# A change to a kernel

A Trainium2 kernel in raw Bass. Each change is traced through the code before it is run; then its result is given, and at the end why.

## The inputs

From the reference program:

~~~python
D_MODEL = 1024
BATCH = 1
SEQ = 1024
DEPTH = 1
DEC_BATCH = 8
DEC_SEQ = 8
PAST_LEN = 2048
PAGE_SIZE = 128
N_HEADS = 8
HEAD_DIM = 64
N_KV_HEADS = 2
GROUP = N_HEADS // N_KV_HEADS
ATTN_WIDTH = N_HEADS * HEAD_DIM
KV_WIDTH = N_KV_HEADS * HEAD_DIM
WINDOW = 128
BLOCK = WINDOW
POOL_WIDTH = D_MODEL // 2
POOL_WINDOWS = (2, 4, 8, 16)
N_POOL_GROUPS = len(POOL_WINDOWS)
POOL_GROUP_WIDTH = POOL_WIDTH // N_POOL_GROUPS
POOL_STATE = max(POOL_WINDOWS) - 1
D_FF = 4 * D_MODEL
N_BUCKETS = 32
MAX_DISTANCE = 128
RMS_EPS = 1e-6
NEG_INF = -1e30
IN_WIDTH = ATTN_WIDTH + 2 * KV_WIDTH + POOL_WIDTH + 2 * D_MODEL
SPLITS = (ATTN_WIDTH, ATTN_WIDTH + KV_WIDTH, ATTN_WIDTH + 2 * KV_WIDTH,
          ATTN_WIDTH + 2 * KV_WIDTH + POOL_WIDTH,
          ATTN_WIDTH + 2 * KV_WIDTH + POOL_WIDTH + D_MODEL)
kernel_name = "hybrid_swa_sink_pool_gated_decode_step"
_drawn_inputs = setup_inputs
def setup_inputs(seed: int = 0) -> dict:
    key = jax.random.key(seed)
    ks = jax.random.split(key, 24)
    nrm = lambda k, shape, s: jax.random.normal(k, shape, jnp.float32) * s
    n_pages = PAST_LEN // PAGE_SIZE
    del n_pages
    return {
        "x_prompt": nrm(ks[0], (BATCH, SEQ, D_MODEL), 1.0),
        "x_sample": nrm(ks[1], (DEC_BATCH, DEC_SEQ, D_MODEL), 1.0),
        "cache_k_win": nrm(ks[2], (DEPTH, DEC_BATCH, WINDOW, N_KV_HEADS, HEAD_DIM), 1.0),
        "cache_v_win": nrm(ks[3], (DEPTH, DEC_BATCH, WINDOW, N_KV_HEADS, HEAD_DIM), 1.0),
        "state_pool": nrm(ks[4], (DEPTH, DEC_BATCH, POOL_STATE, POOL_WIDTH), 1.0),
        "norm_pre_mix": 1.0 + nrm(ks[5], (DEPTH, D_MODEL), 0.05),
        "norm_post_mix": 1.0 + nrm(ks[6], (DEPTH, D_MODEL), 0.05),
        "norm_pre_mlp": 1.0 + nrm(ks[7], (DEPTH, D_MODEL), 0.05),
        "norm_post_mlp": 1.0 + nrm(ks[8], (DEPTH, D_MODEL), 0.05),
        "w_in": nrm(ks[9], (DEPTH, D_MODEL, IN_WIDTH), D_MODEL ** -0.5),
        "b_in": nrm(ks[10], (DEPTH, IN_WIDTH), 0.02),
        "attn_sinks": nrm(ks[11], (DEPTH, N_HEADS), 0.5),
        "rel_bias_table": nrm(ks[12], (N_BUCKETS, N_HEADS), 0.5),
        "w_attn_up": nrm(ks[13], (DEPTH, ATTN_WIDTH, D_MODEL), ATTN_WIDTH ** -0.5),
        "w_pool_grp": nrm(ks[14], (DEPTH, N_POOL_GROUPS, POOL_GROUP_WIDTH, POOL_GROUP_WIDTH), POOL_GROUP_WIDTH ** -0.5),
        "pool_scale": 1.0 + nrm(ks[15], (DEPTH, POOL_WIDTH), 0.1),
        "w_pool_up": nrm(ks[16], (DEPTH, POOL_WIDTH, D_MODEL), POOL_WIDTH ** -0.5),
        "w_out": nrm(ks[17], (DEPTH, D_MODEL, D_MODEL), D_MODEL ** -0.5),
        "w_mlp_up": nrm(ks[18], (DEPTH, D_MODEL, D_FF), D_MODEL ** -0.5),
        "w_mlp_down": nrm(ks[19], (DEPTH, D_FF, D_MODEL), D_FF ** -0.5),
    }
def setup_inputs(seed=0):
    import zlib
    import numpy as np
    out = dict(_drawn_inputs(seed))
    spreads = {}
    factors = {'b_in': 2.69, 'attn_sinks': 8.0}
    for name, (base, spread) in spreads.items():
        noise = np.random.default_rng([zlib.crc32(name.encode()), seed]).standard_normal(out[name].shape)
        drawn = base * np.exp(spread * noise) if base else spread * noise
        out[name] = __import__('jax').numpy.asarray(drawn.astype(out[name].dtype))
    for name, factor in factors.items():
        out[name] = (out[name] * factor).astype(out[name].dtype)
    return out
~~~

## The kernel

This version passes the check below. Parts that the changes do not touch are left out, as marked.

~~~python
import math
from contextlib import ExitStack
import numpy as np
import concourse.bass as bass
from concourse import mybir
D = 1024
SEQ = 1024
NB_DEC, T_DEC = 8, 8
SROWS = NB_DEC * T_DEC
ROWS = SEQ + SROWS
P = 128
KD = D // P
HEADS, HD, KVH = 8, 64, 2
GRP = HEADS // KVH
KVW = KVH * HD
AW = HEADS * HD
WIN = 128
PW = D // 2
PT_ = PW // P
PSTATE = 15
# ... lines 21 to 26 left out
CH = [(0, 384), (384, 384), (768, ROWS - 768)]
NC_ = len(CH)
NBLK = SEQ // P
# ... lines 30 to 35 left out
SCALE = HD ** -0.5
U_K, U_V, U_Q, U_UP = 0, 1, 2, 6
# ... lines 38 to 44 left out
G_D = G_GATE0 + 3 * PT_
# ... lines 46 to 60 left out
def g_in(n, c):
    return 3 * c + n if n <= U_Q else 3 * n + c
# ... lines 63 to 68 left out
def group_reader(g):
    if g < 3 * (U_Q + 1):
# ... lines 71 to 90 left out
A_UNITS = 4 * GRP + 1
A_STEPS = A_UNITS + 2
FILL = NC_ * (U_D - U_Q - 1)
assert FILL == A_STEPS + 2
def filler(i):
    return U_Q + 1 + i // NC_, i % NC_
def build(nc, I, O):
# ... lines 98 to 100 left out
    with ctx:
        T = ROWS * 4
        def at(name, shape, off, dt=f32):
            return nc.alloc_sbuf_tensor_at(name, shape, dt, offset=16512 + off)
        XN, R16, R24, R32 = 0, 16 * T, 24 * T, 32 * T
        A1 = R16 + 19584
        A2 = R32 + 18432
        A3 = 40 * T
        CON = A3 + 8704
        RING = CON + 5472
        xn = at("xn", [P, 2, KD, ROWS], XN, f32r)
        xrow = at("xrow", [P, NBLK, D], R24)
        xrow_s = at("xrow_s", [SROWS, D], A2 + 5120)
        xsq = at("xsq", [P, D], A2)
        rs = at("rs", [P, RT], A2 + 4608)
        ss = at("ss", [P, RT], RING - 64)
        brow = at("brow", [HEADS, 2, FY], R16)
        onehot = at("onehot", [BUCKETS, 2, P], R16 + 3072)
        table = at("table", [BUCKETS, HEADS], R16 + 4096)
# ... lines 120 to 126 stand in the diff
        bias_s = at("bias_s", [P, KVH, KXW + 1], A1 + 12288)
# ... lines 128 to 134 stand in the diff
        kf = at("kf", [P, WIN + SROWS], R32 + 3 * T + 4096)
        vlast = at("vlast", [P, KVW], R32 + 3 * T + 4096)
        vf = at("vf", [P, WIN], R32 + 3 * T + 4864)
        vd_at = [A1 + 8192 + 512 * i for i in range(4)] + [A2 + 15744, R32 + 3 * T + 4864, A3 + 7008]
        vd = [None] + [at(f"vd{b + 1}", [P, KVW], vd_at[b]) for b in range(NBLK - 1)]
        pr = at("pr", [P, 2, 4, 2 * WIN], A2)
        pt = at("pt", [P, 8, P], A2 + 8192)
        pool_s = [at(f"pool_s{i}", [P, 399], A2 + 12288 + 1600 * i) for i in range(2)]
        inv_cnt = at("inv_cnt", [P, PT_, 16], A2 + 15488)
        kxT = at("kxT", [P, NB_DEC, KXW], A3)
        qs = at("qs", [P, NB_DEC, GRP, T_DEC], A3 + 4352)
        src_s = at("src_s", [32, KVH, KXW + 1], A3 + 5376)
        perm_s = at("perm_s", [32, P], A3 + 6496)
        kout = at("kout", [P, 2, KVW], A3 + 7520)
        vcache = at("vcache", [P, NB_DEC, KVW], CON + 1312)
        stout = at("stout", [P, 2, PW], CON + 1312)
        zz = at("zz", [P, 2, PT_, ROWS], R32, f32r)
        sga = at("sga", [P, ROWS], A3)
        sgp = at("sgp", [P, ROWS], A3 + T)
        mix = at("mix", [P, KD, ROWS], R16)
        wo = at("wo", [P, KD, 2, D], R24, f32r)
        xr = at("xr", [P, 2, D], R16)
        h = at("h", [P, 3, D], R16 + 8192)
        n2 = at("n2", [P, 2, D], R16 + 20480)
        g1 = at("g1", [P, D], R16 + 28672)
        rstat = at("rstat", [P, 4, RT], R16 + 34304)
        fold = at("fold", [P, SROWS], R16 + 34464, f32r)
# ... lines 162 to 166 left out
        xf = at("xf", [P, 2, KD, ROWS], XN)
# ... lines 168 to 174 left out
        fo = at("fo", [P, 8, 512], R16)
        fs = at("fs", [P, 2, N_PAIR, 2, SROWS], RING + 8192, f32r)
        wu = at("wu", [P, 2, 2, D], R16 + 16384, f32r)
        slot_at = [RING, R16 + 24576, R16 + 16384, R24 + 65536] + [R24 + 8192 * i for i in range(4)]
# ... lines 179 to 214 left out
        freed = {"A": sem("freed_by_scalar"), "D": sem("freed_by_vector")}
# ... lines 216 to 224 left out
        v_t, v_r, vn_r, ko_r, kf_r, in_hi = (sem(n) for n in ("v_t", "v_r", "vn_r", "ko_r", "kf_r", "in_hi"))
# ... lines 226 to 261 left out
        def slot(n):
# ... lines 263 to 268 left out
            if n == U_Q:
                s, i = wq, 0
            return s[:, i, 0, :], s[:, i, 1, :]
        def slot_free(n):
            if n <= U_Q:
                return 0
            if n <= U_Q + 2:
                return unit_end({U_Q + 1: U_V, U_Q + 2: U_K}[n])
# ... lines 277 to 282 left out
        def lanes(r):
            return slice(0, P if r < NBLK else SROWS)
        def pair(r):
            return slice(2 * (r % 3), 2 * (r % 3) + 2)
        def two(a):
            return a.rearrange("p (a n) -> p a n", a=2)
        def cs(c):
            return slice(CH[c][0], CH[c][0] + CH[c][1])
        def vcol(n):
            return {U_K: GRP, U_V: GRP + 1}.get(n, n - U_Q if n < U_UP else n)
        MX, MM, NM, DD, ES, LL, RR = range(7)
        def up_tile(w):
            return (wr, tw)[w] if w < N_PLAIN else wu
        def up_operand(w, t, part):
            return up_tile(w)[:, 1 - t, part, :]
        def slot_of(s):
            return s % 4 if s < N_LAST else 4 + s - N_LAST
        def plain_bank(w, i):
            return (6, 7, 3, 2)[i] if w else i
        def sum_ready(p, w):
            return w + 1 if p == 3 else N_PAIR + 2 * w + p - 3 if p < 6 else 3 * N_PAIR + w + 1
        def down_bank(p, j):
# ... lines 305 to 310 stand in the diff
            return (0, WIN) if u % 4 == 0 and x % 2 == 0 else (0, 2 * WIN)
        def scores(x):
            return ps[:, 2 + x // 2, (x % 2) * 2 * WIN:(x % 2 + 1) * 2 * WIN]
        def o_place(u, part):
            if u < A_UNITS - 1:
                c0 = 2 * (u % 4) * P
                return qo[:, part, u // 4, c0:c0 + 2 * P], ps[:, 6, 0:2 * P]
            dst = qo[:, part, :, SEQ:ROWS].rearrange("p i (b t) -> p i b t", t=T_DEC)
            src = ps[:, 6, 0:2 * P].rearrange("p (b i t) -> p i b t", b=NB_DEC, i=GRP)
            return dst, src
        @block.sync
        def _(sp):
            def unit(n, s):
                sp.dma_start(raw[:, s, :], I["weights"][n]).then_inc(raw_in[s], 16)
            def x_load(r):
# ... lines 326 to 332 left out
            unit(U_K, 0)
# ... lines 334 to 443 left out
        def _(pool):
# ... lines 445 to 464 left out
            pool.dma_start(bias[:, :, :], bass.AP(tensor=bias_dram.tensor, offset=FY,
                           ap=[[1, P], [2 * FY, HEADS], [1, 2 * WIN]])).then_inc(rev_in, 16)
            for i in range(GRP):
                pool.dma_start(src_s[T_DEC * i:T_DEC * (i + 1), :, 0:KXW], bass.AP(
                    tensor=bias_dram.tensor, offset=2 * FY * i + WIN - T_DEC,
                    ap=[[1, T_DEC], [2 * FY * GRP, KVH], [1, KXW]])).then_inc(src_in, 16)
            pool.dma_start(ups[:, :, :, 0:PSTATE], packed(O_STATE, P, PT_, NB_DEC, PSTATE)).then_inc(st_in, 16)
# ... lines 472 to 474 left out
            pool.dma_start(inv_cnt[:, :, :].rearrange("p t n -> p (t n)"),
                           I["inv_count"].to_broadcast([P, PT_ * 16])).then_inc(late_in, 16)
            for src, dst in (("cache_k_win", "k_win_sample"), ("cache_v_win", "v_win_sample")):
                pool.dma_start(O[dst][0, :, 0:WIN - T_DEC].rearrange("b s g d -> b (s g d)"),
                               I[src][0, :, T_DEC:WIN].rearrange("b s g d -> b (s g d)")).then_inc(moved_out, 16)
            pool.dma_start(O["pool_state_sample"][0, :, 0:PSTATE - T_DEC].rearrange("b s n -> b (s n)"),
                           I["state_pool"][0, :, T_DEC:PSTATE].rearrange("b s n -> b (s n)")).then_inc(moved_out, 16)
            pool.wait_ge(ko_r, 2)
            pool.memset(upp[:, :, 0:PSTATE], 0.0).then_inc(pads, 1)
# ... lines 484 to 496 left out
            def window(src, scratch, w, width, at_col):
                span, cur, n, i = 1, src, width + w - 1, 0
                base = at_col - (w - 1)
                while span < w:
                    n -= span
                    chained(pool.tensor_tensor(scratch[i % 2](0, n), cur(base + span, n), cur(base, n), ALU.add))
# ... lines 503 to 507 left out
            EXT = PSTATE + T_DEC
# ... lines 509 to 511 left out
            for t in range(PT_):
                w = 2 ** (t + 1)
                for c, (c0, width) in enumerate(CH):
                    width = min(width, SEQ - c0)
                    pool.wait_ge(freed["A"], FREED[g_in(U_UP + t, c)][1])
                    s = window(lambda a, n: upp[:, t, a:a + n], row, w, width, PSTATE + c0)
                    first = 16 if c0 == 0 else 0
                    if first:
                        chained(pool.tensor_tensor(s(0, first), s(0, first), inv_cnt[:, t, :], ALU.mult))
                    chained(pool.tensor_scalar(s(first, width - first), s(first, width - first), 1.0 / w, None, ALU.mult))
                    chained(pool.tensor_tensor(upp[:, t, c0:c0 + width], s(0, width),
                                               upp[:, t, PSTATE + c0:PSTATE + c0 + width], ALU.subtract))
                chained(pool.tensor_copy(tails[:, t, 0:PSTATE], upp[:, t, SEQ:SEQ + PSTATE]))
                chained(pool.tensor_copy(tails[:, t, PSTATE:].rearrange("p (b s) -> p b s", s=T_DEC),
                                         ups[:, t, :, PSTATE:]))
                s = window(lambda a, n: ups[:, t, :, a:a + n], per_seq, w, T_DEC, PSTATE)
                chained(pool.tensor_scalar(s(0, T_DEC), s(0, T_DEC), 1.0 / w, None, ALU.mult))
                x = ups[:, t, :, PSTATE:]
                chained(pool.tensor_tensor(x, s(0, T_DEC), x, ALU.subtract))
                pool.sem_inc(pooled, 1)
            pool.wait_ge(st_or, 2)
            pool.dma_start(O["pool_state_prompt"][0, 0], stout[0:PSTATE, 0, :]).then_inc(state_out, 16)
            pool.dma_start(O["pool_state_sample"][0, :, PSTATE - T_DEC:PSTATE],
                           stout[0:SROWS, 1, :]).then_inc(state_out, 16)
            def gain(dst, i):
                pool.dma_start(dst[:, :], packed(O_GAIN + i * D, 1, D).to_broadcast([P, D])).then_inc(g_bc[i], 16)
# ... lines 538 to 556 left out
            for j in range(4):
                pool.wait_ge(ev_d, 10 + j + 1)
                c = c_row(part_c, j)
                pool.tensor_tensor(c, c_row(part_a, j), c, ALU.add).then_inc(ev_p, 1)
            for j in range(4):
                pool.wait_ge(ev_d, 14 + j + 1)
                c = c_row(part_d, j)
                pool.tensor_tensor(c, c_row(part_a, j), c, ALU.add).then_inc(ev_p, 1)
# ... lines 565 to 568 left out
        def _(act):
# ... lines 570 to 574 left out
            def x_stats(r):
# ... lines 576 to 581 left out
                act.activation(rs[0:n, r:r + 1], ss[0:n, r:r + 1], ACT.Sqrt, bias=eps[0:n], scale=1.0 / D).then_inc(x_sd, 1)
# ... lines 583 to 592 left out
            def in_group(n, c):
                g = g_in(n, c)
                c0, w = CH[c]
# ... lines 596 to 598 left out
                if n == U_V:
                    m = min(w, SEQ - c0)
                    one = act.activation(vT[:, c0:c0 + m].rearrange("p (b n) -> p b n", n=P)[:, :, ::-1],
                                         src[:, 0:m].rearrange("p (b n) -> p b n", n=P), ACT.Identity, bias=b)
                    if w > m:
                        act.activation(vT[:, SEQ:], src[:, m:w], ACT.Identity, bias=b)
                        one = act.activation(vf[:, :], src[:, m - WIN:m], ACT.Identity, bias=b)
                    one.then_inc(freed["A"], 1)
                elif n >= U_UP:
                    t = n - U_UP
                    np_ = min(w, SEQ - c0)
                    one = act.activation(upp[:, t, PSTATE + c0:PSTATE + c0 + np_], src[:, 0:np_], ACT.Identity, bias=b)
                    if w > np_:
                        one = act.activation(ups[:, t, :, PSTATE:],
# ... lines 613 to 620 stand in the diff
            act.wait_ge(x_sd, 1)
            x_stats(0)
            x_stats(1)
            x_stats(2)
            x_high(0)
            split(U_K)
            x_high(1)
            x_high_by_halves(2)
            x_stats(3)
            split(U_V)
            x_stats(4)
            act.wait_ge(vec_in, 16)
            in_group(U_K, 0)
            x_high(3)
            x_stats(5)
            split(U_Q)
# ... lines 637 to 640 left out
            in_group(U_Q, 0)
            x_stats(7)
            x_stats(8)
            in_group(U_K, 1)
# ... lines 645 to 648 left out
            in_group(U_Q, 1)
            in_group(U_K, 2)
            in_group(U_V, 2)
            split(U_Q + 1)
            in_group(U_Q, 2)
# ... lines 654 to 660 left out
            split(U_Q + 2)
            for s in range(A_STEPS):
# ... lines 663 to 670 left out
                if u < A_UNITS:
                    act.wait_ge(stats, u + 1)
                    act.activation(stat[:, ES, u % 4, :], stat[:, DD, u % 4, :], ACT.Exp, scale=SCALE)
                    for x in range(4):
                        k0, kw = keys(u, x)
                        p_ = pr[:, u % 2, x, k0:k0 + kw]
                        one = act.activation(p_, p_, ACT.Exp, bias=stat[:, NM, u % 4, x:x + 1], scale=SCALE,
                                             accum_out=stat[:, LL, u % 4, x:x + 1])
                    one.then_inc(expd, 1)
# ... lines 680 to 686 left out
                if 0 <= u < A_UNITS:
                    act.wait_ge(pv, u + 1)
                    dst, src = o_place(u, 0)
                    act.activation(dst, src, ACT.Copy).then_inc(o_hi, 1)
            in_group(*filler(FILL - 1))
            def gate(j, x, c):
# ... lines 693 to 696 left out
                act.activation((sga, sgp)[x][:, cs(c)], ps[:, bank_of(g), 0:CH[c][1]], ACT.Sigmoid,
                               bias=vec[:, 10 + KD * x + j:11 + KD * x + j]).then_inc(freed["A"], 1)
# ... lines 699 to 705 left out
            act.activation(stout[0:PSTATE, 0, :], ps[0:PSTATE, 6, :], ACT.Copy).then_inc(st_or, 1)
            act.activation(stout[0:SROWS, 1, :], ps[0:SROWS, 7, :], ACT.Copy).then_inc(st_or, 1)
            for t in range(PT_):
                for c in range(NC_):
                    g = G_GRP + NC_ * t + c
                    act.wait_ge(done, g + 1)
                    act.activation(zz[:, 0, t, cs(c)], ps[:, bank_of(g), 0:CH[c][1]], ACT.Copy,
# ... lines 713 to 721 left out
            for c in range(NC_):
                act.wait_ge(mixed, 3 * (KD - 1))
                act.activation(xn[:, 0, 0:KD - 1, cs(c)], mix[:, 0:KD - 1, cs(c)], ACT.Copy).then_inc(m_hi, 1)
# ... lines 725 to 729 left out
                act.activation(xn[:, 0, KD - 1, cs(c)], mix[:, KD - 1, cs(c)], ACT.Copy).then_inc(m_hi, 1)
            def product_root(r):
# ... lines 732 to 735 left out
                act.activation(rstat[q, 1, r:r + 1], rstat[q, 0, r:r + 1], ACT.Sqrt, bias=eps[q], scale=1.0 / D)\
                    .then_inc(e_sd, 1)
            def h_root(r):
# ... lines 739 to 742 left out
                act.activation(rstat[q, 3, r:r + 1], rstat[q, 2, r:r + 1], ACT.Sqrt, bias=eps[q], scale=1.0 / D)\
# ... lines 744 to 753 left out
            act.activation(xs[:, :, :, :], xn[:, :, :, SEQ:ROWS].rearrange("p a k n -> p k a n").bitcast(f32), ACT.Copy)\
# ... lines 755 to 809 left out
            def relu_square(dst, bank, n):
                x = fo[:, dst, :]
# ... lines 812 to 814 left out
            def plain_relu(w, i, dst):
                act.wait_ge(up_c, 4 * w + i + 1)
                relu_square(dst, plain_bank(w, i), 8 * w + 2 * i)
# ... lines 818 to 832 left out
            act.activation(xs[:, :, :, :], xn[:, :, :, SEQ:ROWS].rearrange("p a k n -> p k a n").bitcast(f32), ACT.Copy)\
# ... lines 834 to 858 left out
            def high(s):
# ... lines 860 to 873 left out
            for w in range(N_PLAIN, N_PAIR):
# ... lines 875 to 884 left out
                else:
                    high(0)
                    high(1)
# ... lines 888 to 892 left out
            def keep(p, dst):
                if p == 3:
                    act.wait_ge(b_pe, 4 * N_PAIR)
                for j in range(4):
                    act.wait_ge(b_t, 4 * p + j + 1)
                    act.activation(c_row(dst, j), ps[:, down_bank(p, j), :], ACT.Copy).then_inc(ev_a, 1)
# ... lines 899 to 903 left out
            def row_root(r, first, second):
                summed(act.activation(ysq[:, 0:512], first, ACT.Square, accum_out=rstat[:, 0, r:r + 1]))
                summed(act.activation(rstat[:, 2, r:r + 1], rstat[:, 0, r:r + 1], ACT.Identity, bias=eps, scale=1.0 / D))
                summed(act.activation(ysq[:, 512:], second, ACT.Square, accum_out=rstat[:, 3, r:r + 1]))
                act.activation(rstat[:, 1, r:r + 1], rstat[:, 3, r:r + 1], ACT.Sqrt, bias=rstat[:, 2, r:r + 1], scale=1.0 / D)\
                    .then_inc(y_sd, 1)
            for s in STEP_ORDER[2:]:
                high(s)
# ... lines 912 to 931 left out
                if p == 5 and w == 13:
                    act.wait_ge(y_row, 2)
                    summed(act.activation(ysq[0:SROWS, :], yrow[0:SROWS, :], ACT.Square, accum_out=rstat[0:SROWS, 0, 8:9]))
                    act.activation(rstat[0:SROWS, 1, 8:9], rstat[0:SROWS, 0, 8:9], ACT.Sqrt, bias=eps[0:SROWS], scale=1.0 / D)\
                        .then_inc(y_sd, 1)
                if p == 6 and w in (3, 5, 7, 9):
# ... lines 938 to 941 left out
                    act.activation(rstat[:, 2, r:r + 1], rstat[:, 0, r:r + 1], ACT.Identity, bias=eps, scale=1.0 / D)\
                        .then_inc(y_a, 1)
            for j in range(4):
# ... lines 945 to 948 left out
                act.activation(rstat[:, 1, r:r + 1], rstat[:, 3, r:r + 1], ACT.Sqrt, bias=rstat[:, 2, r:r + 1], scale=1.0 / D)\
# ... lines 950 to 953 left out
        def _(dve):
            def lo(n):
                dve.wait_ge(w_hi, n + 1)
                hi_, lo_ = slot(n)
                dve.tensor_tensor(lo_, raw[:, n % 2, :], hi_.bitcast(f32), ALU.subtract).then_inc(w_lo, 1)
# ... lines 959 to 971 left out
            def x_low_by_halves(r):
                dve.wait_ge(x_hi, r + 1)
                for half, ready in enumerate((xl_half, x_lo)):
                    k = slice(4 * half, 4 * half + 4)
                    src = ps[:, 2 + 2 * (r % 2) + half, :].rearrange("p (k n) -> p k n", n=P)
                    dve.tensor_tensor(xn[:, 1, k, r * P:(r + 1) * P], src,
                                      xn[:, 0, k, r * P:(r + 1) * P].bitcast(f32), ALU.subtract).then_inc(ready, 1)
            def x_low(r):
                n = P if r < NBLK else SROWS
                dve.wait_ge(x_hi, r + 1)
                src = ps[:, 2 + 2 * (r % 2):4 + 2 * (r % 2), :].rearrange("p a (k n) -> p (a k) n", n=P)
                dve.tensor_tensor(xn[:, 1, :, r * P:r * P + n], src[:, :, 0:n],
                                  xn[:, 0, :, r * P:r * P + n].bitcast(f32), ALU.subtract).then_inc(x_lo, 1)
            his = [0]
            def in_group(n, c):
                g = g_in(n, c)
                w = CH[c][1]
                b = vec[:, vcol(n):vcol(n) + 1]
                if n == U_V or n >= U_UP:
                    return
                his[0] += 1
                if his[0] == 1:
# ... lines 994 to 1000 stand in the diff
                        dve.tensor_scalar(kf[:, :], src[:, w - SROWS - WIN:w], b, None, ALU.add).then_inc(kf_r, 1)
# ... lines 1002 to 1009 stand in the diff
            for half, ready in enumerate((x_half, x_n)):
                dve.wait_ge(g_p, half + 1)
                x = xrow[:, 0, half * 512:(half + 1) * 512]
                dve.scalar_tensor_tensor(out=x, in0=x, scalar=rs[:, 0:1], in1=ps[:, 6 + half, :],
                                         op0=ALU.mult, op1=ALU.mult).then_inc(ready, 1)
            x_scale(1)
            x_scale(2)
            x_low_by_halves(0)
            lo(U_K)
            x_low(1)
            x_low(2)
            dve.wait_ge(brow_p, 1)
            dve.wait_ge(consts, 2)
            dve.tensor_scalar(brow[:, 0, WIN:2 * WIN], ps[0:HEADS, 1, 0:P], 1.0 / SCALE, None, ALU.mult)
# ... lines 1024 to 1028 left out
            in_group(U_K, 0)
            x_low(3)
            x_scale(5)
            lo(U_Q)
# ... lines 1033 to 1035 left out
            in_group(U_Q, 0)
            x_scale(7)
            x_scale(8)
            in_group(U_K, 1)
# ... lines 1040 to 1042 left out
            in_group(U_Q, 1)
            in_group(U_K, 2)
            lo(U_Q + 1)
            in_group(U_Q, 2)
            dve.wait_ge(sb_p, 1)
            chained(dve.tensor_copy(bias_s[:, :, :], ps[:, 5, 0:KVH * (KXW + 1)].rearrange("p (g n) -> p g n", g=KVH)))
# ... lines 1049 to 1053 left out
            for b in range(1, NBLK):
                dve.tensor_tensor(vd[b][:, :], vr[:, b - 1, :], vr[:, b, :], ALU.subtract).then_inc(v_diff, 1)
            in_group(*filler(0))
            lo(U_Q + 2)
            for s in range(A_STEPS):
                u = s
                if u < A_UNITS:
# ... lines 1061 to 1065 left out
                    for x in range(4):
                        k0, kw = keys(u, x)
                        bi = bias_s[:, x // 2, 0:KXW] if u == A_UNITS - 1 else bias[:, GRP * (x // 2) + u // 4, k0:k0 + kw]
                        one = dve.tensor_tensor_reduce(out=pr[:, u % 2, x, k0:k0 + kw], in0=scores(x)[:, k0:k0 + kw],
                                                       in1=bi, scale=1.0, scalar=-3e38, op0=ALU.add, op1=ALU.max,
                                                       accum_out=stat[:, MX, u % 4, x:x + 1])
                    one.then_inc(s_free, 1)
                    dve.wait_ge(s_free, u + 1)
                    if u < A_UNITS - 1:
                        sk = sink[:, :].rearrange("p (g i) -> p g i", g=KVH)[:, :, u // 4:u // 4 + 1].to_broadcast([P, KVH, 2])
                    else:
                        sk = bias_s[:, :, KXW:].to_broadcast([P, KVH, 2])
                    v4 = lambda row: stat[:, row, u % 4, :].rearrange("p (g b) -> p g b", g=KVH)
                    chained(dve.tensor_tensor(v4(MM), v4(MX), sk, ALU.max))
                    dve.tensor_tensor(v4(DD), sk, v4(MM), ALU.subtract)
# ... lines 1081 to 1094 left out
                if 0 <= u < A_UNITS:
                    dve.wait_ge(expd, u + 1)
                    chained(dve.tensor_tensor(stat[:, RR, u % 4, :], stat[:, LL, u % 4, :], stat[:, ES, u % 4, :], ALU.add))
                    chained(dve.reciprocal(stat[:, RR, u % 4, :], stat[:, RR, u % 4, :]))
                    if u < A_UNITS - 1:
                        both = slice(1, 4, 2) if u % 4 == 0 else slice(0, 4)
                        p_ = pr[:, u % 2, both, 0:WIN]
                        dve.tensor_tensor(p_, p_, pr[:, u % 2, both, WIN:], ALU.add).then_inc(p_one, 1)
                        dve.wait_ge(p_one, u + 1)
                    for x in range(4):
                        k0, kw = keys(u, x) if u == A_UNITS - 1 else (0, WIN)
                        p_ = pr[:, u % 2, x, k0:k0 + kw]
                        one = dve.tensor_scalar(p_, p_, stat[:, RR, u % 4, x:x + 1], None, ALU.mult)
                    one.then_inc(p_norm, 1)
# ... lines 1109 to 1113 left out
                if 0 <= u < A_UNITS:
                    dve.wait_ge(o_hi, u + 1)
                    dst, src = o_place(u, 1)
                    dve.tensor_tensor(dst, src, o_place(u, 0)[0].bitcast(f32), ALU.subtract).then_inc(o_lo, 1)
# ... lines 1118 to 1120 left out
            for t in range(PT_):
                for c in range(NC_):
                    g = G_GRP + NC_ * t + c
                    dve.wait_ge(z_hi, NC_ * t + c + 1)
                    dve.scalar_tensor_tensor(out=zz[:, 1, t, cs(c)], in0=ps[:, bank_of(g), 0:CH[c][1]],
                                             scalar=vec[:, V_PS + t:V_PS + t + 1], in1=zz[:, 0, t, cs(c)].bitcast(f32),
                                             op0=ALU.mult, op1=ALU.subtract).then_inc(freed["D"], 1)
            def mix_part(j, c, x):
                w, g = CH[c][1], g_mix(j, c, x)
                gate = (sga, sgp)[x][:, cs(c)]
                dve.wait_ge(done, g + 1)
                dve.wait_ge(freed["A"], FREED[g_gate(j, x, c)][1])
                dve.tensor_tensor(gate, ps[:, bank_of(g), 0:w], gate, ALU.mult).then_inc(freed["D"], 1)
                if x:
                    dve.wait_ge(freed["D"], FREED[g][1])
                    dve.tensor_tensor(mix[:, j, cs(c)], sga[:, cs(c)], gate, ALU.add).then_inc(mixed, 1)
            def mix_low(c, last):
                k0, k1 = (KD - 1, KD) if last else (0, KD - 1)
                dve.wait_ge(m_hi, 2 * c + last + 1)
                dve.tensor_tensor(xn[:, 1, k0:k1, cs(c)], mix[:, k0:k1, cs(c)], xn[:, 0, k0:k1, cs(c)].bitcast(f32),
                                  ALU.subtract).then_inc(m_lo, 1)
# ... lines 1142 to 1161 left out
            dve.tensor_tensor(fold[:, :], ident[:, 0:SROWS], ident[:, SROWS:P], ALU.add).then_inc(folds, 1)
            def gained(r):
# ... lines 1164 to 1174 left out
                dve.scalar_tensor_tensor(out=h[q, r % 3, :], in0=h[q, r % 3, :], scalar=rstat[q, 1, r:r + 1],
                                         in1=xr[q, r % 2, :], op0=ALU.mult, op1=ALU.add).then_inc(h_r, 1)
# ... lines 1177 to 1187 left out
            def n_low(r):
# ... lines 1189 to 1191 left out
                dve.tensor_tensor(xn[:, 1, :, r * P:r * P + n], src[:, :, 0:n],
                                  xn[:, 0, :, r * P:r * P + n].bitcast(f32), ALU.subtract).then_inc(n2_lo, 1)
# ... lines 1194 to 1215 left out
            def up_low(w, t):
                n = U_M + 2 * w + t
                dve.wait_ge(w_hi, n + 1)
                dve.tensor_tensor(up_operand(w, t, 1), raw[:, t, :], up_operand(w, t, 0).bitcast(f32), ALU.subtract).then_inc(w_lo, 1)
            def hidden(dst, x):
                dve.scalar_tensor_tensor(out=fo[:, dst, :], in0=x, scalar=0.0, in1=x, op0=ALU.max, op1=ALU.mult).then_inc(f_r, 1)
            def hidden_sums(w):
# ... lines 1223 to 1229 left out
                dve.tensor_tensor(f(F_S1), f(F_A21), f(F_A22), ALU.add).then_inc(f_sum, 1)
                dve.tensor_tensor(f(F_S3), f(F_A11), f(F_A21), ALU.subtract).then_inc(f_sum, 1)
                dve.wait_ge(f_sum, 4 * w + 1)
                dve.tensor_tensor(f(F_S2), f(F_S1), f(F_A11), ALU.subtract).then_inc(f_sum, 1)
                dve.wait_ge(f_sum, 4 * w + 3)
                dve.tensor_tensor(f(F_S4), f(F_A12), f(F_S2), ALU.subtract).then_inc(f_sum, 1)
            def hidden_sample_low(w):
                dve.wait_ge(fs_h, w + 1)
                dve.tensor_tensor(fs[:, :, w, 1, :], fsf[:, :, :], fs[:, :, w, 0, :].bitcast(f32), ALU.subtract).then_inc(fs_l, 1)
            def block(part, half_k, half_r):
                return xn[:, part, 4 * half_k:4 * half_k + 4, 512 * half_r:512 * half_r + 512].bitcast(f32)
            def sum_1():
                s1 = s_raw[:, S1, 1, :, :]
                chained(dve.tensor_tensor(s1, block(0, 0, 1), block(0, 1, 1), ALU.add))
                chained(dve.tensor_tensor(s1, s1, block(1, 0, 1), ALU.add))
                dve.tensor_tensor(s1, s1, block(1, 1, 1), ALU.add).then_inc(s_sum, 1)
            def sum_2():
                s1, s2 = s_raw[:, S1, 1, :, :], s_raw[:, S2, 1, :, :]
                dve.wait_ge(s_sum, 1)
                chained(dve.tensor_tensor(s2, s1, block(0, 0, 0), ALU.subtract))
                dve.tensor_tensor(s2, s2, block(1, 0, 0), ALU.subtract).then_inc(s_sum, 1)
            def sum_4():
# ... lines 1252 to 1254 left out
                dve.tensor_tensor(s4, s4, block(1, 1, 0), ALU.add).then_inc(s_sum, 1)
            def sum_3():
# ... lines 1257 to 1259 left out
                dve.tensor_tensor(s3, s3, block(1, 1, 1), ALU.add).then_inc(s_sum, 1)
# ... lines 1261 to 1264 left out
            def up_sums_first(w):
# ... lines 1266 to 1268 left out
                dve.tensor_tensor(twf[:, 1, 1, 512:], raw[:, 1, 0:512], raw[:, 0, 0:512], ALU.subtract).then_inc(t_sum, 1)
                dve.wait_ge(t_sum, 4 * (w - N_PLAIN) + 1)
                dve.tensor_tensor(twf[:, 1, 1, 0:512], raw[:, 1, 512:], twf[:, 1, 1, 512:], ALU.subtract).then_inc(t_sum, 1)
            def up_sums_last(w):
# ... lines 1273 to 1276 left out
                dve.tensor_tensor(twf[:, 0, 1, 0:512], raw[:, 1, 512:], raw[:, 1, 0:512], ALU.subtract).then_inc(t_sum, 1)
                dve.wait_ge(t_sum, 4 * (w - N_PLAIN) + 2)
                dve.tensor_tensor(twf[:, 0, 1, 512:], raw[:, 0, 512:], twf[:, 1, 1, 0:512], ALU.subtract).then_inc(t_sum, 1)
            def up_sum_low(w, u):
                dve.wait_ge(t_hi, 2 * (w - N_PLAIN) + (1 if u else 2))
                dve.wait_ge(t_sum, 4 * (w - N_PLAIN) + 4)
                dve.tensor_tensor(tw[:, u, 1, :], twf[:, u, 1, :], tw[:, u, 0, :].bitcast(f32), ALU.subtract).then_inc(t_lo, 1)
            dve.wait_ge(es_c, 1)
            dve.tensor_tensor(two(s_lo[:, :]), ps[:, pair(RT - 1), :], two(s_hi[:, :]).bitcast(f32), ALU.subtract).then_inc(es_l, 1)
# ... lines 1286 to 1313 left out
            def low(s):
# ... lines 1315 to 1318 left out
                dve.tensor_tensor(x[:, 3, :], wb[RAW_OF[p]][:, w, :], x[:, 2, :].bitcast(f32), ALU.subtract).then_inc(b_lo, 1)
            for w in range(N_PLAIN, N_PAIR):
# ... lines 1321 to 1323 left out
                dve.tensor_tensor(c11, ps[:, 1, :], c11, ALU.add).then_inc(c_add, 1)
# ... lines 1325 to 1331 left out
                dve.tensor_tensor(c22, ps[:, 0, :], c22, ALU.add).then_inc(c_add, 1)
# ... lines 1333 to 1338 left out
                if w + 1 == N_PAIR:
                    low(0)
                    low(1)
                dve.wait_ge(up_m, 7 * q + 6)
                dve.tensor_tensor(c12, ps[:, 2, :], c12, ALU.add).then_inc(c_add, 1)
# ... lines 1344 to 1353 left out
            def weight_sum(n, w):
                b11, b21, b22, b12 = (wb[i][:, w, :] for i in range(4))
                out, x, y = ((b12, b12, b11), (b22, b22, b12), (b11, b22, b11), (b21, b21, b22))[n - 1]
                dve.tensor_tensor(out, x, y, ALU.subtract).then_inc(b_sum, 1)
            def gathered(p, j, dst, other):
                dve.wait_ge(b_t, 4 * p + j + 1)
                dve.tensor_tensor(c_row(dst, j), c_row(other, j), ps[:, down_bank(p, j), :], ALU.add).then_inc(ev_d, 1)
            def finish(i, r, out, terms):
# ... lines 1362 to 1366 left out
                for half, x in terms:
                    cols = slice(512 * half, 512 * half + 512)
                    one = dve.scalar_tensor_tensor(out=out[q, cols], in0=x, scalar=rstat[q, 1, r:r + 1], in1=out[q, cols],
                                                   op0=ALU.mult, op1=ALU.add)
                one.then_inc(y_r, 1)
            for s in STEP_ORDER[2:]:
                low(s)
# ... lines 1374 to 1397 left out
                if p == 4 and w == 1:
# ... lines 1399 to 1402 left out
                    dve.tensor_tensor(acc_s[:, 512:], acc_s[:, 512:], ps[:, 7, :], ALU.add).then_inc(ev_d, 1)
                if p == 4 and w == 3:
                    dve.wait_ge(ys_h, 1)
                    dve.tensor_tensor(ys_lo[:, :], acc_s[:, :], ys_hi[:, :].bitcast(f32), ALU.subtract).then_inc(ys_l, 1)
# ... lines 1407 to 1436 left out
            def last_half(j, half, x):
                r = 4 + j
                out = hb2[:, j, 512 * half:512 * half + 512]
                return dve.scalar_tensor_tensor(out=out, in0=x, scalar=rstat[:, 1, r:r + 1], in1=out, op0=ALU.mult, op1=ALU.add)
# ... lines 1441 to 1461 left out
        def _(pe):
            def need(n):
                pe.wait_ge(w_lo, n + 1)
            def bank_free(g):
                q = before_in_bank(g)
                if q >= 0:
                    pe.wait_ge(freed[FREED[q][0]], FREED[q][1])
            def products(out, terms, inc, part=None):
# ... lines 1470 to 1474 left out
                if inc:
                    mm.then_inc(done if part is None else part, 1)
                elif part is not None:
                    mm.then_inc(part, 1)
# ... lines 1479 to 1481 left out
            def rows(t, k, c):
                return t[:, 0, k, cs(c)], t[:, 1, k, cs(c)]
            def full_group(g, n, c):
                bank_free(g)
                products(ps[:, bank_of(g), 0:CH[c][1]], [(wtile(n, k), rows(xn, k, c)) for k in range(KD)], True)
            def turn(out, src, n=P):
                return pe.transpose(out, src, ident[0:n, 0:n])
            def backwards(t, first, n):
                return t[:, first:first + n][:, ::-1]
# ... lines 1491 to 1523 left out
            pe.wait_ge(w_hi, U_K + 1)
            out = ps[:, bank_of(g_in(U_K, 0)), 0:CH[0][1]]
            for k in range(KD):
                if k == KD // 2:
                    pe.wait_ge(x_hi, NC_)
                pe.matmul(out, wtile(U_K, k)[0], rows(xn, k, 0)[0], start=(k == 0), stop=False)
            need(U_K)
            for k in range(KD):
                pe.matmul(out, wtile(U_K, k)[1], rows(xn, k, 0)[0], start=False, stop=False)
            pe.wait_ge(x_lo, NC_)
            for k in range(KD):
                mm = pe.matmul(out, wtile(U_K, k)[0], rows(xn, k, 0)[1], start=False, stop=(k == KD - 1))
# ... lines 1536 to 1541 left out
            kv_group(U_Q, 0)
            kv_group(U_K, 1)
# ... lines 1544 to 1547 left out
            kv_group(U_Q, 1)
            kv_group(U_K, 2)
            kv_group(U_V, 2)
            kv_group(U_Q, 2)
            pe.wait_ge(x_lo, RT)
            pe.wait_ge(src_in, 16 * 7)
            pe.matmul(ps[:, 5, 0:KVH * (KXW + 1)], perm_s[:, :], src_s[:, :, :], start=True, stop=True).then_inc(sb_p, 1)
            pe.wait_ge(freed["A"], FREED[g_in(U_V, 2)][1])
# ... lines 1556 to 1558 left out
            for b in range(NB_DEC):
                turn(ps[0:T_DEC, 6 + b // 4, (b % 4) * P:(b % 4 + 1) * P], vT[:, SEQ + b * T_DEC:SEQ + (b + 1) * T_DEC])
            turn(ps[:, 4, 0:P], kf[:, 0:WIN])
            turn(ps[:, 4, 2 * P:3 * P], vf[:, :])
            turn(ps[0:SROWS, 4, P:2 * P], kf[:, WIN:]).then_inc(v_t, 1)
            def score_products(u):
                if u == 0:
                    pe.wait_ge(dvs, 2)
                    pe.wait_ge(v_r, 1)
                    pe.wait_ge(vn_r, 1)
                    pe.wait_ge(ko_r, 3)
                if u:
                    pe.wait_ge(s_free, u)
                if u < A_UNITS - 1:
                    if u % 4 == 0:
# ... lines 1574 to 1587 stand in the diff
                        for g in range(KVH):
                            lane, part = slice(g * HD, (g + 1) * HD), slice(32 * (b % 4), 32 * (b % 4) + 32)
                            mm = pe.matmul(scores(2 * g + b // 4)[part, 0:KXW], qs[lane, b, :, :].rearrange("p i t -> p (i t)"),
                                           kxT[lane, b, :], start=True, stop=True)
                mm.then_inc(qk, 1)
            def turn_probs(u):
                pe.wait_ge(p_norm, u + 1)
                if u:
                    pe.wait_ge(pt_a, u)
                    pe.wait_ge(pt_d, u)
                else:
                    pe.wait_ge(ko_r, 3)
                for x in range(4):
                    if u < A_UNITS - 1:
                        mm = turn(ps[:, 4, x * P:(x + 1) * P], pr[:, u % 2, x, 0:WIN])
                        continue
                    k0, kw = keys(u, x)
                    for h in range(2):
                        a, n = h * WIN, min(WIN, k0 + kw - h * WIN)
# ... lines 1607 to 1611 left out
            def weigh_values(u):
# ... lines 1613 to 1618 left out
                if u < A_UNITS - 1:
                    for i in range(2):
                        b = 2 * (u % 4) + i
                        for g in range(KVH):
                            mm = pe.matmul(ps[g * HD:(g + 1) * HD, 6, i * P:(i + 1) * P],
                                           vr[:, b, g * HD:(g + 1) * HD], pt[:, 2 * g + i, :], start=True, stop=(b == 0))
                        for g in range(KVH):
                            if b:
                                mm = pe.matmul(ps[g * HD:(g + 1) * HD, 6, i * P:(i + 1) * P],
                                               vd[b][:, g * HD:(g + 1) * HD], pt[:, 4 + 2 * g + i, :], start=False, stop=True)
                else:
                    pe.wait_ge(late_in, 16 * 3)
                    for b in range(NB_DEC):
                        part, cols = slice(32 * (b % 4), 32 * (b % 4) + 32), slice(32 * b, 32 * b + 32)
                        for g in range(KVH):
                            pe.matmul(ps[g * HD:(g + 1) * HD, 6, cols], vcache[:, b, g * HD:(g + 1) * HD],
                                      pt[:, 2 * (2 * g + b // 4), part], start=True, stop=False)
                        for g in range(KVH):
                            mm = pe.matmul(ps[g * HD:(g + 1) * HD, 6, cols], vnew[:, b, g * HD:(g + 1) * HD],
                                           pt[0:T_DEC, 2 * (2 * g + b // 4) + 1, part], start=False, stop=True)
# ... lines 1639 to 1660 left out
            pe.wait_ge(pooled, PT_)
            pe.wait_ge(o_lo, A_UNITS)
            for t in range(PT_):
                turn(ps[0:PSTATE, 6, t * P:(t + 1) * P], tails[:, t, 0:PSTATE])
            for t in range(PT_):
                mm = turn(ps[0:SROWS, 7, t * P:(t + 1) * P], tails[:, t, PSTATE:])
            mm.then_inc(st_o, 1)
            for t in range(PT_):
                for c in range(NC_):
                    g = G_GRP + NC_ * t + c
                    bank_free(g)
                    c0, w = CH[c]
                    np_ = min(w, SEQ - c0)
                    mm = pe.matmul(ps[:, bank_of(g), 0:np_], wgrp[:, t, :], upp[:, t, c0:c0 + np_],
                                   start=True, stop=True)
                    if w > np_:
                        mm = pe.matmul(ps[:, bank_of(g), np_:w], wgrp[:, t, :], ups[:, t, :, PSTATE:], start=True, stop=True)
                    mm.then_inc(done, 1)
            for j in range(KD):
# ... lines 1680 to 1683 left out
                for c, x in mix_order(j):
                    if (j, c, x) == (0, 0, 1):
                        pe.wait_ge(freed["D"], FREED[G_GRP + NC_ * PT_ - 1][1])
                    g = g_mix(j, c, x)
                    bank_free(g)
                    products(ps[:, bank_of(g), 0:CH[c][1]],
                             [(wtile(n + 2, 4 * x + k), rows((qo, zz)[x], k, c)) for k in range(4)], True)
            def row_products(out, stationary, moving, first, last):
                (sh, sl), (mh, ml) = stationary, moving
                mm = []
                for s, m, start, stop in ((sh, mh, first, False), (sh, ml, False, False), (sl, mh, False, last)):
# ... lines 1695 to 1697 left out
            def sample_products(out, both, moving, first, last):
                for part in range(2):
                    for half in range(2):
                        mm = pe.matmul(out[:, half, :], both, moving[part][:, half * 512:(half + 1) * 512],
                                       start=first and part == 0, stop=last and part == 1)
# ... lines 1703 to 1725 left out
            def sample_sum(out, high, low, inc):
                for part, src in enumerate((high, low)):
                    for half in range(2):
                        mm = pe.matmul(out[0:SROWS, half, :], fold[:, :], src[:, half * 512:(half + 1) * 512],
                                       start=part == 0, stop=part == 1)
                mm.then_inc(inc, 1)
            for k in range(KD):
                need(U_E + k)
                pe.wait_ge(m_lo, 2 if k == KD - 1 else 1)
                for r in (2, 0, 1) if k == 0 else range(3):
                    if k == 0 and r == 0:
                        pe.wait_ge(freed["D"], D0)
# ... lines 1738 to 1756 left out
            def plain_up(w, i, t, half):
# ... lines 1758 to 1760 left out
                cols = slice(half * 512, half * 512 + 512)
                products(ps[:, plain_bank(w, i), :], [((up_operand(w, t, 0)[:, k * P:(k + 1) * P], up_operand(w, t, 1)[:, k * P:(k + 1) * P]),
                                        (xn[:, 0, k, cols], xn[:, 1, k, cols])) for k in range(KD)], True, up_c)
            def up_sample(w):
                if w:
                    pe.wait_ge(s_cp, w)
                both = up_tile(w)
                out = ps[:, 4, 0:2 * P].rearrange("p (a n) -> p a n", a=2)
                for k in range(KD):
                    for part in range(2):
                        mm = pe.matmul(out, xs[:, k, :, :].rearrange("p a n -> p (a n)"), both[:, :, part, k * P:(k + 1) * P],
                                       start=k == 0 and part == 0, stop=k == KD - 1 and part == 1)
# ... lines 1773 to 1780 left out
            def product(bank, rows_, cols_, first):
                (ah, al), (bh, bl) = rows_, cols_
                for k in range(4):
                    c = slice(k * P, (k + 1) * P)
                    pe.matmul(ps[:, bank, :], bh[:, c], ah[:, k, :], start=first and k == 0, stop=False, skip_group_check=True)
# ... lines 1786 to 1788 left out
            def block_of(half_k, half_r):
                k, c = slice(4 * half_k, 4 * half_k + 4), slice(512 * half_r, 512 * half_r + 512)
# ... lines 1791 to 1793 left out
            def columns(tile_, u, half):
                c = slice(512 * half, 512 * half + 512)
# ... lines 1796 to 1900 left out
            def down_sample(p, w):
                x = op[slot_of(N_PAIR * p + w)]
                both = fs[:, p in (1, 2), w, :, :].rearrange("p a n -> p (a n)")
                pe.matmul(ps[:, 7, :], both, x[:, 2, :], start=w == 0 and p in (0, 2), stop=False, skip_group_check=True)
                return pe.matmul(ps[:, 7, :], both, x[:, 3, :], start=False, stop=w == N_PAIR - 1, skip_group_check=True)
            def sample_row(half):
                cols = slice(512 * half, 512 * half + 512)
                pe.matmul(ps[0:SROWS, 7, :], fold[:, :], ys_hi[:, cols], start=True, stop=False)
                pe.matmul(ps[0:SROWS, 7, :], fold[:, :], ys_lo[:, cols], start=False, stop=True).then_inc(y_fold, 1)
# ... lines 1910 to 1967 left out
def weight_units(x):
# ... lines 1969 to 1976 left out
    both = np.concatenate([by_tile(au), by_tile(x["w_pool_up"][0])], axis=2)
# ... lines 1978 to 2005 left out
    for name, shape in _OUTS:
# ... lines 2007 to 2010 left out
~~~

## The check

Each version is built for the chip and then run in the instruction-level simulator with its race detector on. The run must end, and the outputs must be finite and agree with the reference within bounds. A version can fail by a data race, a semaphore race, a deadlock, NaN or inf, wrong values, a read of memory that it has not written, or a refusal by the build. The simulator fills memory that was never written with NaN and refuses most reads of bytes that still belong to an earlier tile.

## Change 1, to the kernel above

~~~diff
--- before.py
+++ after.py
@@ -120,7 +120,7 @@
         g_row = at("g_row", [1, D], R16 + 12544)
         one_row = at("one_row", [1, P], R16 + 16640)
         wq = at("wq", [P, 1, 2, D], R16 + 4352, f32r)
-        upp = at("upp", [P, PT_, PSTATE + SEQ], R16)
+        upp = at("upp", [P, PT_, PSTATE + SEQ], R16 + 16)
         ups = at("ups", [P, PT_, NB_DEC, PSTATE + T_DEC], R16 + 16640)
         bias = at("bias", [P, HEADS, 2 * WIN], A1)
         wgrp = at("wgrp", [P, PT_, P], A1 + 10240)
@@ -128,7 +128,8 @@
         stat = at("stat", [P, 7, 4, 4], A1 + 13408)
         tails = at("tails", [P, PT_, PSTATE + SROWS], A1 + 13856)
         qo = at("qo", [P, 2, GRP, ROWS], R24, f32r)
-        kk = at("kk", [P, 2, ROWS], R32, f32r)
+        kk = at("kk", [P, KVH, ROWS], R32, f32r)
+        kl = at("kl", [P, SEQ], R16 + 12544, f32r)
         vT = at("vT", [P, ROWS], R32 + 2 * T)
         vnew = at("vnew", [T_DEC, NB_DEC, KVW], R32 + 2 * T)
         vr = at("vr", [P, NBLK, KVW], R32 + 3 * T)
@@ -305,6 +306,8 @@
             return BANKS[(4 * p + j) % 7]
         def c_row(part, j):
             return part_b[j // 2][:, j % 2, :] if part is part_b else part[:, j, :]
+        def lane_of(g):
+            return slice(g * HD, (g + 1) * HD)
         def keys(u, x):
             if u == A_UNITS - 1:
                 return 0, KXW
@@ -613,8 +616,13 @@
                                              src[:, np_:w].rearrange("p (b s) -> p b s", s=T_DEC), ACT.Identity, bias=b)
                     one.then_inc(freed["A"], 1)
                 else:
-                    dst = kk[:, 0, cs(c)] if n == U_K else qo[:, 0, n - U_Q, cs(c)]
-                    act.activation(dst, src, ACT.Identity, bias=b).then_inc(in_hi, 1)
+                    for g in range(KVH):
+                        own, other = lane_of(g), lane_of(1 - g)
+                        dst = kk[:, g, cs(c)] if n == U_K else qo[:, g, n - U_Q, cs(c)]
+                        if n == U_K:
+                            act.activation(dst[other], src[own], ACT.Identity, bias=b[own])
+                        one = act.activation(dst[own], src[own], ACT.Identity, bias=b[own])
+                    one.then_inc(in_hi, 1)
             act.dma_start(g_row[:, :], I["norm_pre_mix"]).then_inc(gbc_in, 16)
             act.wait_ge(eps_set, 1)
             act.activation(rs[:, 0:1], eps, ACT.Sqrt).then_inc(x_sd, 1)
@@ -994,7 +1002,6 @@
                     dve.wait_ge(vec_in, 16)
                 dve.wait_ge(in_hi, his[0])
                 src = ps[:, bank_of(g), 0:w]
-                dst = kk if n == U_K else qo[:, :, n - U_Q, :]
                 if c == NC_ - 1:
                     new = src[:, w - SROWS:w]
                     if n == U_K:
@@ -1002,8 +1009,17 @@
                         dve.tensor_scalar(kxT[:, :, WIN:], new.rearrange("p (b s) -> p b s", s=T_DEC), b, None, ALU.add)
                     else:
                         dve.tensor_scalar(qs[:, :, n - U_Q, :], new.rearrange("p (b s) -> p b s", s=T_DEC), b, None, ALU.add)
-                dve.scalar_tensor_tensor(out=dst[:, 1, cs(c)], in0=src, scalar=b, in1=dst[:, 0, cs(c)].bitcast(f32),
-                                         op0=ALU.add, op1=ALU.subtract).then_inc(freed["D"], 1)
+                for g in range(KVH):
+                    own, other = lane_of(g), lane_of(1 - g)
+                    if n == U_K:
+                        cols = slice(CH[c][0], min(CH[c][0] + w, SEQ))
+                        low, high = kl[own, cols], kk[own, g, cols]
+                    else:
+                        low, high = qo[other, g, n - U_Q, cs(c)], qo[own, g, n - U_Q, cs(c)]
+                    m = low.shape[1]
+                    one = dve.scalar_tensor_tensor(out=low, in0=src[own, 0:m], scalar=b[own], in1=high.bitcast(f32),
+                                                   op0=ALU.add, op1=ALU.subtract)
+                one.then_inc(freed["D"], 1)
             dve.wait_ge(x_sd, 2)
             dve.reciprocal(rs[:, 0:1], rs[:, 0:1]).then_inc(x_rs, 1)
             dve.wait_ge(x_rs, 1)
@@ -1574,14 +1590,11 @@
                         pe.wait_ge(freed["D"], FREED[g_in(U_Q + u // 4, 2)][1])
                     for x in (0, 2, 1, 3):
                         g, b, (k0, kw) = x // 2, 2 * (u % 4) + x % 2, keys(u, x)
-                        lane = slice(g * HD, (g + 1) * HD)
                         first = (b + 1) * P - kw
-                        q_ = [qo[lane, part, u // 4, b * P:(b + 1) * P] for part in range(2)]
-                        k_ = [backwards(kk[lane, part, :], first, kw) for part in range(2)]
+                        both = qo[:, g, u // 4, b * P:(b + 1) * P]
                         out = scores(x)[:, k0:k0 + kw]
-                        pe.matmul(out, q_[0], k_[0], start=True, stop=False)
-                        pe.matmul(out, q_[0], k_[1], start=False, stop=False)
-                        mm = pe.matmul(out, q_[1], k_[0], start=False, stop=True)
+                        pe.matmul(out, both, backwards(kk[:, g, :], first, kw), start=True, stop=False)
+                        mm = pe.matmul(out, both[lane_of(g)], backwards(kl[lane_of(g), :], first, kw), start=False, stop=True)
                 else:
                     pe.wait_ge(kc_in, 16)
                     for b in range(NB_DEC):
~~~

### Trace

1. Hunks in order.
   - `upp` moves up 16 bytes.
   - `kk` keeps its size, but its middle index is now the KV head. `kl` [P, 1024] f32r is new at R16+12544.
   - `lane_of(g)` is new.
   - ACT `in_group` writes `kk[:, g]` on both lane halves and `qo` on its own lanes, with one `in_hi` increment.
   - DVE drops `dst`. It writes the K low part to `kl[own]` and the Q low part to `qo[other, g]`, with one `freed["D"]` increment.
   - PE `score_products` goes from three K=64 matmuls to one K=128 and one K=64, into banks 2 and 3.

2. Bytes, relative to R16.
   - `upp` has 4 x 1039 x 4 = 16624 bytes, so it covers 16..16640. `ups` starts at 16640, so the two meet exactly.
   - `wq` covers 4352..12544. `kl` covers 12544..16640, the same bytes as `g_row`. `one_row` starts at 16640.
   - Row t of `upp` starts at 16+4156t: 16, 4172, 8328, 12484. The 15 pad columns of t=3 are 12484..12544, so they end where `kl` starts. Columns 15..1038 of t=3 are exactly `kl`.
   - Total space does not grow.

3. Does the early `pool.memset(upp[:, :, 0:PSTATE], 0.0)` hit live bytes? Pads lie at 16..76, 4172..4232, 8328..8388 and 12484..12544.
   - The first is in `brow`, as before. The second lies between `table` (ends at 4128) and `wq`.
   - The last two are in `wq`, where the old ones also lay. The memset follows `pool.wait_ge(ko_r, 2)`. The `ko_r` producers are left out, but the moved pads touch no tensor other than those touched before.
   - `kl` is untouched by the memset.

4. Does the first `kl` write race with the read of `g_row`? `in_group(U_K, 0)` on DVE writes `kl[own, 0:384]`. Earlier on the same queue DVE executed `dve.wait_ge(g_p, half + 1)` for both halves. Those waits mark the PE gain products, which read `g_row`, as finished. The PE lines themselves are left out, but `ps[:, 6 + half, :]` holds the gain rows in both halves by then. That orders read before write, and the DMA that filled `g_row` came earlier still.

5. Does ACT write `upp` t=3 before PE has finished with `kl`?
   - `FILL` = 17+2+2 = 21 = 3 x (U_D-3). `filler(i)` gives n = 3+i//3, so n=9 (t=3) is i = 18, 19, 20.
   - One filler precedes the loop and one follows it, which leaves 19 for 19 steps: filler s+1 in step s. Filler 18 therefore belongs to step 17.
   - `kl` is last read at u=15. Unit 16 uses `kxT`.
   - ACT's write needs `done` of a PE group issued after score 15. The Trainium skill's TensorE page says matmuls start and complete in program order, so this `done` covers the `kl` reads. The exact PE loop lines are left out, but the margin is about two steps.
   - Fillers 9..17 write t=0..2, whose bytes end at 12484. Pool's in-place writes for t≤2 also stay below `kl`, and those for t=3 wait on `freed["A"]` of that group.

6. Contents of `kk`.
   - For g=0, ACT writes `dst[64:128]` from `src[0:64]` with `b[0:64]`, then `dst[0:64]` from the same source. For g=1 the halves are mirrored.
   - Each `kk[:, g]` thus holds head g's rounded K on both halves, all 128 lanes.
   - Input and bias start at the same partition and only the output starts elsewhere, at 0 or 64. The DVE page's hold model gives an output its own start quadrant. The Trainium skill does not say outright that ACT may shift by 64, and it states no ban. Each operand is a 64-partition run at a quadrant boundary stepped through dim 0.

7. Contents of `qo`.
   - ACT writes `qo[0:64, 0]` and `qo[64:128, 1]`.
   - DVE writes `qo[64:128, 0]` from `src[0:64]+b-qo[0:64, 0]` and the mirror for g=1.
   - The four targets are disjoint and cover both planes. `in1` and the scalar share a start quadrant, `in0` is the only PSUM tensor, and there is only one SBUF tensor input, so the two-SBUF-input hang clause does not apply.

8. Shapes on DVE. For K, c=0: columns 0:384, m=384. For c=1: 384:768, m=384. For c=2: `min(768+320, 1024)`, so 768:1024 and m=256, with `src[own, 0:256]` matching `kk[own, g, 768:1024]`. For Q, c=2, m=320. The sample columns of `kl` do not exist, and PE never asks for them: `first+kw` = (b+1)·128, at most 1024. The sample scores use `qs` and `kxT`, whose writes stay.

9. Semaphores. ACT increments `in_hi` once per group, on the last of four (K) or two (Q) instructions. DVE waits for `his[0]`, then reads. ACT's queue is strict FIFO, so the increment follows its siblings. `freed["D"]` still rises once per group, so the `FREED` numbers hold. PE at u%4==0 waits for `freed["D"]` of `g_in(U_Q + u // 4, 2)`. DVE issues all K groups before U_Q's last chunk, so `kl`, and through `in_hi` both halves of `kk`, are covered. There is no new wait, hence no new cycle. ACT and DVE do not read one bank together, since DVE starts only after ACT's last read.

10. Scores, u=1, x=2: g=1, b=2, kw=256, first=128.
    - `both` = `qo[:, 1, 0, 256:384]`. Lanes 64..127 hold q high and lanes 0..63 q low. Against `kk[:, 1]` this gives qh·kh + ql·kh.
    - The second matmul, on lanes 64..127, gives qh·kl. The sum is the same three products as before, with the same `start` and `stop` region.
    - u=0, x=0 has kw=128, first=0 and behaves alike. u=15, x=3 has b=7, first=768, ending at 1024.

11. Could row tiles collide in a bank? Bank 2+x//2 = 2+g. Bank 2 gets full-array and row-0 matmuls, bank 3 full-array and row-64 matmuls. Among these score matmuls, row tiles 0 and 64 never share a bank. A full-array matmul takes every row group, so it cannot run as a separate row tile beside the K=64 one. `weigh_values` also adds a K=8 product after a K=128 one in bank 6.

12. Reuse of `qo` by outputs. `o_place(u, 0)` and `(u, 1)` overwrite columns 256(u%4).. of index u//4 after `pv`, which comes after the scores of u. Unit u reads both planes only at its own columns, and later units read other columns. Filler Q groups for index i+1 write other planes' columns than index i. No live q is lost.

13. Names. The removed `lane` is redefined in the sample branch. The removed `dst` has no further printed use in DVE `in_group`. `lane_of` sits in the enclosing scope. `b[own]` and `both[lane_of(g)]` slice the partition dimension, as `eps[0:n]` does.

14. Weighing. No fault follows from the printed lines. The riskiest new access is `kl` over `upp` t=3. It is closed by the 16-byte shift for the pads, and by `filler(i)` putting n=9 after the scores of u=15 for the data. Residual risk lies in the cross-lane ACT/DVE writes and in the omitted PE loop. The forecast is a pass.

Verdict before the run: it passes the check (chance of passing: 87 in 100).

### Result

The version was refused by the build.

~~~text
AssertionError: SBUF tensor upp_61 offset=86160 not aligned to 32
  line 2021, in kernel: build(nc, ins, outs)
  line 123, in build: upp = at("upp", [P, PT_, PSTATE + SEQ], R16 + 16)
  line 104, in at: return nc.alloc_sbuf_tensor_at(name, shape, dt, offset=16512 + off)
~~~

## Trying a fix

The assertion wants each SBUF tensor placed by `at`, as `at` calls `alloc_sbuf_tensor_at` here, to start at a multiple of 32. With `T` = 4352, `R16` is 69632; `at` adds 16512, so the old `upp` started at 86144 = 32 x 2692. Change 1 wrote `R16 + 16`, hence 86160, with 16 left over. The other new tensor, `kl`, starts at 98688 = 32 x 3084. A repair needs an aligned `upp` whose pads miss `kl` and whose end does not pass `ups` at 16640. Relative to `R16`, the old start gives 0..16624, and the t=3 pads are 12468..12528, which end before `kl` at 12544. So the shift was never needed. `R16 + 32` would put the end at 16656, inside `ups`, and those pads at 12500..12560, reaching into `kl`.

~~~diff
--- before.py
+++ after.py
@@ -121,5 +121,5 @@
         one_row = at("one_row", [1, P], R16 + 16640)
         wq = at("wq", [P, 1, 2, D], R16 + 4352, f32r)
-        upp = at("upp", [P, PT_, PSTATE + SEQ], R16 + 16)
+        upp = at("upp", [P, PT_, PSTATE + SEQ], R16)
         ups = at("ups", [P, PT_, NB_DEC, PSTATE + T_DEC], R16 + 16640)
         bias = at("bias", [P, HEADS, 2 * WIN], A1)
~~~

Offset 86144 meets the assertion, and `kl` keeps its aligned place. Rows t=0..2 of `upp` end at 12468, below `kl`, and the early memset stops at 12528. Only the t=3 data overlaps `kl`, and its fillers come after the last score that reads `kl`. No count or space total moves. The build stopped before the cross-lane writes and the merged score products were tested, so a second fault could still show there; a pass is more likely. Chance of passing: 86 in 100.

The patched version passed the check.

The patch cures the fault for the check: the build accepts `upp` at `R16`, and the simulator found nothing wrong with the cross-lane writes or merged score products, though the patched version was not run on a chip. It gives up only the 16-byte shift and adds no order. The forecast's claim that the t=3 fillers follow the last score reading `kl` rests partly on PE lines left out.

## Why change 1 failed

The rule that decides is the builder's: a tensor placed by `alloc_sbuf_tensor_at`, called as `at` calls it here, must start at a multiple of 32 bytes. It comes from the message. The Trainium skill's SBUF page asks for a start at a multiple of the element size, which the refused address meets for 4-byte elements, so the builder is stricter here. Before the change, every printed offset kept to 32 bytes.

On a chip. The build refuses this version, so no program exists and nothing reaches a chip.

The trace in hindsight. The forecast was wrong. Step 2 worked only relative to R16 ("`upp` has 4 x 1039 x 4 = 16624 bytes, so it covers 16..16640") and tested size and overlap. It never formed the absolute address through `offset=16512 + off`, and it took 16 bytes to be a legal shift without checking.

The printed declarations gave a warning. Odd-looking constants such as 5472, 1312, 13408, 13856, 34464 and 7008 are all multiples of 32, as are 16512 and T = 4352. `R16 + 16` breaks the pattern.

Step 14 then credited "the 16-byte shift for the pads" with closing the overlap. The shift closes nothing that the old base left open, because the pads at `R16` already end 16 bytes below `kl`.

The byte counts in steps 2 and 3 are right for the shifted base, and the filler count in step 5 recounts correctly. The worries about the cross-lane writes and the PE order concern lines that the patched version keeps, and it passed.

To carry over. When a change moves a tensor placed with `alloc_sbuf_tensor_at`, called as `at` calls it here, form its absolute byte offset, base included, and check that it is a multiple of 32 as well as checking size and overlap.
